# A change to a kernel

A Trainium2 kernel in Tile. Each change is traced through the code before it is run; then its result is given, and at the end why.

## The inputs

From the reference program:

~~~python
D_MODEL = 1024
BATCH = 1
SEQ = 512
DEPTH = 1
POOL_WINDOWS = (2, 4, 8, 16)
N_POOL_GROUPS = len(POOL_WINDOWS)
POOL_WIDTH = D_MODEL
POOL_GROUP = POOL_WIDTH // N_POOL_GROUPS
HEAD_DIM = 64
N_Q_HEADS = D_MODEL // HEAD_DIM
N_KV_HEADS = 2
GQA_GROUP = N_Q_HEADS // N_KV_HEADS
WINDOW = 128
BLOCK = 128
ROPE_DIM = HEAD_DIM // 4
ROPE_THETA = 500000.0
Q_WIDTH = N_Q_HEADS * HEAD_DIM
KV_WIDTH = N_KV_HEADS * HEAD_DIM
D_FF = 2816
CONV_WIDTH = 3
EPS = 1e-6
IN_WIDTH = POOL_WIDTH + Q_WIDTH + 2 * KV_WIDTH + 2 * D_MODEL
N_META = 16
GRID_W = 64
DN_HEADS = 4
DN_HEAD_DIM = 128
DN_WIDTH = DN_HEADS * DN_HEAD_DIM
DN_CHUNK = 64
CONV_W = 5
AT_Q_HEADS = 8
AT_KV_HEADS = 2
AT_HEAD_DIM = 64
AT_WIDTH = AT_Q_HEADS * AT_HEAD_DIM
AT_KV_WIDTH = AT_KV_HEADS * AT_HEAD_DIM
Q_BLOCK = 128
ROPE_THETA_2 = 10000.0
ROPE_AXIS_DIM = AT_HEAD_DIM // 2
D_FF_2 = 4 * D_MODEL
MIX_WIDTH = DN_WIDTH + AT_WIDTH
IN_COLS = 4 * DN_WIDTH + 4 * DN_HEADS + AT_WIDTH + 2 * AT_KV_WIDTH
def setup_inputs(seed=0):
    out = dict(first_inputs(seed))
    for name, value in second_inputs(seed + 1).items():
        if name != "x":
            out[name + "_2"] = value
    return out
def setup_inputs(seed=0):
    import zlib
    import numpy as np
    out = dict(_drawn_inputs(seed))
    spreads = {}
    factors = {'q_norm': 8.0,
     'k_norm': 8.0,
     'sinks': 53.69,
     'conv_b': 3.098,
     'dn_out_norm_2': 11.736,
     'q_norm_2': 24.29,
     'k_norm_2': 24.654,
     'norm_mix_pre_2': 2.869,
     'norm_mix_post_2': 4.116,
     'norm_mlp_pre_2': 15.132,
     'norm_mlp_post_2': 57.929}
    for name, (base, spread) in spreads.items():
        noise = np.random.default_rng([zlib.crc32(name.encode()), seed]).standard_normal(out[name].shape)
        drawn = base * np.exp(spread * noise) if base else spread * noise
        out[name] = __import__('jax').numpy.asarray(drawn.astype(out[name].dtype))
    for name, factor in factors.items():
        out[name] = (out[name] * factor).astype(out[name].dtype)
    return out
~~~

## The kernel

This version passes the check below. Parts that the changes do not touch are left out, as marked.

~~~python
from contextlib import ExitStack
import numpy as np
import concourse.bass as bass
import concourse.tile as tile
from concourse import mybir
F32 = mybir.dt.float32
F32R = mybir.dt.float32r
BF16 = mybir.dt.bfloat16
I32 = mybir.dt.int32
AF = mybir.ActivationFunctionType
ALU = mybir.AluOpType
AX = mybir.AxisListType
PSUM = bass.MemoryType.PSUM
P = 128
D = 1024
NT = 512
NM = 16
# ... lines 18 to 22 left out
def build(tc, I, O, dbg=None):
    nc = tc.nc
    V, S, G, T = nc.vector, nc.scalar, nc.gpsimd, nc.tensor
    es = ExitStack()
    cst = es.enter_context(tc.tile_pool(name="cst", bufs=1))
# ... lines 28 to 30 left out
    sm = es.enter_context(tc.tile_pool(name="sm", bufs=2))
# ... lines 32 to 43 left out
    def bank(name, tag="mm"):
        tag = banks["n"].get("is", {}).get(tag, tag)
        if tag not in banks["n"]:
            turn[tag] = turn.get(tag, 0) + 1
            tag = tag[turn[tag] % len(tag)]
        return banks["pool"].tile([P, 512], F32, name=name, tag=tag, bufs=banks["n"][tag])
# ... lines 50 to 62 left out
    def split(src, hi, lo, eng=None):
        S.copy(hi, src)
        (eng or V).tensor_tensor(lo, src, hi.bitcast(F32), ALU.subtract)
# ... lines 66 to 71 left out
        for _ in range(3):
# ... lines 73 to 89 left out
    at1 = at1_es.enter_context(tc.tile_pool(name="at1", bufs=1))
    ident = cst.tile([P, P], F32, name="ident")
# ... lines 92 to 108 left out
    def bcast(ap, shape):
        return ap.to_broadcast(list(shape))
    def norm_rows(acc, dim, name, meta=False, bc=None, tiles=range(4)):
# ... lines 112 to 131 left out
        if meta:
            dm = sm.tile([NM, NM], F32, name=f"dm_{name}", tag="dm", bufs=1)
            V.tensor_scalar(dm, ident[:NM, :NM], r[:NM, nt:n], None, ALU.mult)
            pm = bank(f"nm_{name}", "pv")
# ... lines 136 to 146 left out
        S.activation(hh, src, AF.Copy, scale=g)
        V.scalar_tensor_tensor(hl, src, g, hh.bitcast(F32), ALU.mult, ALU.subtract)
    def norm_cols(xs, gname, name):
        hs, ls = [], []
        acc = at(f"acc{name}", "acc")
        for k in range(KD):
            hh, hl = at(f"{name}h{k}", "Ah", F32R), at(f"{name}l{k}", "Al", F32R)
# ... lines 154 to 178 left out
    for k in range(KD):
        xt = at(f"x{k}", "X")
        nc.sync.dma_start(xt, I["xT"][:, k])
        hh, hl = at(f"h1h{k}", "Ah", F32R), at(f"h1l{k}", "Al", F32R)
# ... lines 183 to 211 left out
        for kq in range(4):
# ... lines 213 to 223 left out
        for kq in range(2):
# ... lines 225 to 288 left out
        S.activation(out, z, AF.Tanh, bias=hb[:, t:t + 1], scale=0.5)
# ... lines 290 to 310 left out
    def a1_s(n):
# ... lines 312 to 320 left out
        for hp in range(4):
            ps = bank(f"s{i}_{kv}_{hp}", "s")
            for j in range(2):
                h = hp * 2 + j
# ... lines 325 to 328 left out
            for j in range(2):
                h = hp * 2 + j
# ... lines 331 to 333 left out
        for h in range(8):
            S.activation(sb[:, h, :nk], sb[:, h, :nk], AF.Exp, bias=ng[:, h:h + 1], accum_out=dn[:, h:h + 1])
        V.tensor_tensor(es_, sink[:, hs], mx, ALU.subtract)
        S.activation(es_, es_, AF.Exp)
# ... lines 338 to 343 left out
    def a1_v(n):
# ... lines 345 to 350 left out
        for kt in kts:
            tok = i - 1 + kt
            c = (kt - k0) * P
            for par in range(2):
                ps = bank(f"pt{i}_{kv}_{kt}_{par}", "tu")
                for j in range(4):
                    T.transpose(ps[:, j * P:j * P + P], sb[:, 2 * j + par, c:c + P], ident)
                ph = at1.tile([P, 512], F32R, name=f"ph{i}_{kv}_{kt}_{par}", tag="ph", bufs=2)
                pl = at1.tile([P, 512], F32R, name=f"pl{i}_{kv}_{kt}_{par}", tag="pl", bufs=2)
                split(ps, ph, pl)
# ... lines 361 to 372 left out
    for g in range(4):
        pdh, pdl = [], []
        for t in (2 * g, 2 * g + 1):
            ps = proj_cols(I["w_u"][t], f"u{t}", h1h, h1l)
            u = at1.tile([P, 16 + NT], F32, name=f"pu{t}", tag="pu", bufs=3)
            G.memset(u[:, :16], 0.0)
# ... lines 379 to 381 left out
            while w < (2 << g):
                s2 = at1.tile([P, 16 + NT], F32, name=f"ps{t}_{w}", tag="pu", bufs=3)
                G.tensor_tensor(s2[:, w:], s[:, w:], s[:, :16 + NT - w], ALU.add)
                if 2 * w < (2 << g):
                    G.memset(s2[:, :w], 0.0)
# ... lines 387 to 390 left out
            V.scalar_tensor_tensor(pd, s[:, 16:], 1.0 / w, u[:, 16:], ALU.mult, ALU.subtract)
            V.tensor_tensor(pd[:, :n], s[:, 16:16 + n], invcnt[:, g, :n], ALU.mult)
            V.tensor_tensor(pd[:, :n], pd[:, :n], u[:, 16:16 + n], ALU.subtract)
            hh = at1.tile([P, NT], F32R, name=f"pdh{t}", tag="pdh", bufs=2)
            hl = at1.tile([P, NT], F32R, name=f"pdl{t}", tag="pdl", bufs=2)
            split(pd, hh, hl)
            pdh.append(hh)
            pdl.append(hl)
# ... lines 399 to 404 left out
        for d in range(2):
            t = 2 * g + d
            ps = bank(f"pm{t}")
# ... lines 408 to 410 left out
            a = at(f"ap{t}", "X")
            S.activation(a, ps, AF.Copy, scale=hps[:, t:t + 1])
# ... lines 413 to 416 left out
    for t in range(8):
        V.tensor_tensor(ap_[t], ap_[t], gat[t // 4][:, t % 4], ALU.add)
        hh, hl = at(f"mh{t}", "Ah", F32R), at(f"ml{t}", "Al", F32R)
        split(ap_[t], hh, hl)
        mh.append(hh)
        ml.append(hl)
    at1_es.close()
    x1 = []
    for t in range(8):
        ps = proj_cols(I["w_out"][t], f"wo{t}", mh, ml)
        xt = at(f"xr{t}", "X")
# ... lines 428 to 432 left out
    f1 = f1_es.enter_context(tc.tile_pool(name="f1", bufs=1))
# ... lines 434 to 437 left out
    def up_conv(t):
        nup[0] += 1
        ps = proj_cols(I["w_up"][t], f"up{t}", h2h, h2l, tag=("mm", "s", "mm", "t", "mm", "s", "u")[nup[0] % 7])
# ... lines 441 to 444 left out
        S.activation(y, u[:, 2:], AF.Identity, bias=vcol("conv_b", t), scale=vcol("conv_w", 88 + t))
# ... lines 446 to 448 left out
    for hf in range(2):
        sh, sl = [], []
        for j in range(11):
# ... lines 452 to 455 left out
            S.activation(th, yg, AF.Tanh, scale=0.5)
# ... lines 457 to 459 left out
            hl = f1.tile([P, NT], F32R, name=f"fl{t}", tag="fl", bufs=11)
            split(th, hh, hl, G)
            sh.append(hh)
            sl.append(hl)
# ... lines 464 to 466 left out
    f1_es.close()
    x2 = x1
    dump("x2", x2)
    if dbg == "b1":
        bank_es[0].close()
        es.close()
# ... lines 473 to 477 left out
    set_banks("ps2", **{t: 1 for t in "abcuxyzv"}, **{"is": {"mm": "abc", "s": "xyz", "pv": "v"}})
    p_es = ExitStack()
    dp = p_es.enter_context(tc.tile_pool(name="dp", bufs=1))
    a_es = ExitStack()
    a2 = a_es.enter_context(tc.tile_pool(name="a2", bufs=1))
# ... lines 483 to 491 left out
    G.memset(zero, 0.0)
# ... lines 493 to 497 left out
    V.tensor_reduce(accm[:, 0:NM], msq, AX.X, ALU.add)
    uh, ul = [], []
    for k in range(KD):
        g = vcol("norm_mix_pre", k)
        hh, hl = at(f"uh{k}", "Ah", F32R, NM + NT), at(f"ul{k}", "Al", F32R, NM + NT)
        scaled_split(mt[:, k], g, hh[:, :NM], hl[:, :NM])
        scaled_split(x2[k], g, hh[:, NM:], hl[:, NM:])
        uh.append(hh)
        ul.append(hl)
# ... lines 507 to 510 left out
    def proj_rows2(kvp):
# ... lines 512 to 514 left out
        pss = [bank(f"pa{kvp}_{i}", "sssu"[i] if kvp else ("mm", "mm", "mm", "u")[i]) for i in range(4)]
        if kvp:
            pss.append(bank("pa_m", "pv"))
        for kq in range(KD // kper):
            wh, wl = wload(I["w_aqkv"][4 * kvp + kq], WU, f"aqkv{kvp}_{kq}")
            for kk in range(kper):
                k = kq * kper + kk
                c = slice(kk * ncol, kk * ncol + ncol)
                for i, (t0, n) in enumerate(tl):
                    t = slice(t0, t0 + n)
                    mm3(pss[i][:n, :ncol], uh[k][:, t], ul[k][:, t], wh[:, c], wl[:, c], k == 0, k == KD - 1)
        for i, (t0, n) in enumerate(tl):
            S.activation(akv[:n, i] if kvp else aq[i][:n, :ncol], pss[i][:n, :ncol], AF.Copy, scale=ru[:n, i:i + 1])
# ... lines 528 to 530 left out
    for a in (0, 128, 256):
        G.memset(v2[:, :, a:a + 64], 0.0)
    def norm_rope2(E, pool, i0, ni, z, n, nh, w, scale, name):
        m = ni * nh
        qd = pool.tile([P, m, 2, 64], F32, name=f"qe{name}", tag=f"qe{m}", bufs=1)[:n]
        q0 = qd[:, :, 0]
        q4 = q0.rearrange("p (i h) d -> p i h d", i=ni)
        S.activation(q4, z, AF.Square)
        ss = sm.tile([P, 8], F32, name=f"ss2{name}", tag="ss")[:n, :m]
        V.tensor_reduce(ss, q0, AX.X, ALU.add)
        V.tensor_scalar(ss, ss, 1.0 / 64, EPS, ALU.mult, ALU.add)
        r = rsqrt(ss, m, f"2{name}", parts=n)
        if scale != 1.0:
            V.tensor_scalar(r, r, scale, None, ALU.mult)
        E.tensor_tensor(z, z, bcast(r.rearrange("p (i h) -> p i h", i=ni)[:, :, :, None], [n, ni, nh, 64]), ALU.mult)
        E.tensor_tensor(z, z, bcast(w[:n, None, None, :], [n, ni, nh, 64]), ALU.mult)
        if i0 is None:
            V.tensor_copy(q4, z)
        else:
            z6 = z.rearrange("p i h (a b f) -> p i h a b f", a=2, b=2)
            q6 = q4.rearrange("p i h (a b f) -> p i h a b f", a=2, b=2)
            for a in range(2):
                t1 = pool.tile([P, 2, ni, nh, 16], F32, name=f"rt2{name}", tag=f"rt2{m}", bufs=2)
                xa, xb = z6[:, :, :, a, 0], z6[:, :, :, a, 1]
                cs = bcast(tab[:, i0:i0 + ni, None, a * 16:a * 16 + 16], [P, ni, nh, 16])
                sn = bcast(tab[:, i0:i0 + ni, None, 32 + a * 16:48 + a * 16], [P, ni, nh, 16])
# ... lines 557 to 560 left out
                E.tensor_tensor(q6[:, :, :, a, 0], q6[:, :, :, a, 0], t1[:, 0], ALU.subtract)
                E.tensor_tensor(q6[:, :, :, a, 1], q6[:, :, :, a, 1], t1[:, 1], ALU.add)
        S.copy(qd[:, :, 1], q0)
        return qd.rearrange("p h a d -> p h (a d)")
    def kv_prep2():
        for i in range(5):
            n = toks[i][1]
            S.copy(vmid(v2, i, n), akv[:n, i, 128:256].rearrange("p (v d) -> p v d", d=64))
        kd = norm_rope2(V, a2, 0, 4, akv[:, :4, :128].rearrange("p i (h d) -> p i h d", d=64), P, 2, wqk2[:, 1], 1.0, "k")
        km = norm_rope2(V, a2, None, 1, akv[:NM, 4:, :128].rearrange("p i (h d) -> p i h d", d=64), NM, 2, wqk2[:, 1], 1.0, "m")
        for kv in range(2):
            ps = bank(f"k2t{kv}", "s")
            for i in range(4):
                T.transpose(ps[:, i * P:i * P + P], kd[:, i * 2 + kv], ident)
            split(ps, kh2[kv][:, :NT], kl2[kv][:, :NT])
        ps = bank("k2tm", "s")
        for kv in range(2):
            T.transpose(ps[:, kv * NM:kv * NM + NM], km[:, kv], ident[:NM, :NM])
        for kv in range(2):
            split(ps[:, kv * NM:kv * NM + NM], kh2[kv][:, NT:], kl2[kv][:, NT:])
    def proj528(w, name, M=P, tags=("mm", "mm")):
        wh, wl = wload(w, 8 * M, name)
        out = []
        for a in range(2):
            ps = bank(f"pd{a}_{name}", tags[a])[:M, :264]
            t = slice(a * 264, a * 264 + 264)
            for k in range(KD):
                c = slice(k * M, k * M + M)
# ... lines 589 to 596 left out
    rq = dp.tile([P, 4, 4], F32, name="rq")
    dns = [(h, w) for h in range(4) for w in "kqv"]
    DT = [("mm", "mm"), ("mm", "s"), ("mm", "mm"), ("s", "mm")]
    def dn_conv(n):
# ... lines 601 to 605 left out
        u = a2.tile([P, 532], F32, name=f"cu_{name}", tag="cu", bufs=2)
# ... lines 607 to 617 left out
        S.activation(y, u[:, c0 + 2:c0 + 2 + nn], AF.Copy, scale=vcol("conv_w_2", 24 + t))
        for j in (0, 1, 3, 4):
            V.scalar_tensor_tensor(y, u[:, c0 + j:c0 + j + nn], vcol("conv_w_2", 12 * j + t), y, ALU.mult, ALU.add)
        S.activation(u[:, c0:c0 + nn], y, AF.Tanh, scale=0.5)
        V.scalar_tensor_tensor(y, u[:, c0:c0 + nn], 1.0, y, ALU.add, ALU.mult)
        cv[n] = y
    def dn_rows(n):
# ... lines 625 to 628 left out
        if w == "v":
            ps = bank(f"tr_v{h}", "s")
            for c in range(4):
                T.transpose(ps[:, c * P:c * P + P], y[:, NM + c * P:NM + c * P + P], ident)
            pm = bank(f"trm_v{h}", "pv")
            T.transpose(pm[:NM, :P], y[:, :NM], ident)
            vt[h] = dp.tile([P, 4, P], F32, name=f"vt{h}", tag="vt", bufs=4)
            for c in range(4):
                S.activation(vt[h][:, c], ps[:, c * P:c * P + P], AF.Copy, scale=sk[h][:, c:c + 1])
            S.activation(vtm[:, h], pm[:NM, :P], AF.Copy, scale=sk[h][:NM, 4:5])
# ... lines 639 to 642 left out
        for a, x in ((0, k[:, NM:]), (5, y)):
            ps = bank(f"tr_{a}{h}", "su"[a // 5])
            sq = at(f"lq{a}{h}", "sq")
            for c in range(4):
                s = slice(c * P, c * P + P)
                T.transpose(ps[:, s], x[:, s], ident)
            for c in range(4):
                s = slice(c * P, c * P + P)
                S.activation(sq[:, s], ps[:, s], AF.Square, scale=0.5, accum_out=t[:, a + c:a + c + 1])
            if a == 0 and h < 2:
                kt[h] = kts0[:, h]
                S.copy(kt[h], ps)
        pm = bank(f"trm_k{h}", "pv")
        T.transpose(pm[:NM, :P], k[:, :NM], ident)
        S.copy(ktm[:, h], pm[:NM, :P])
        S.activation(sq[:NM, :P], ktm[:, h], AF.Square, scale=0.5, accum_out=t[:NM, 4:5])
# ... lines 659 to 662 left out
        V.tensor_scalar(rq[:, :, h], r[:, 5:9], 0.5 * P ** -0.5, None, ALU.mult)
        V.scalar_tensor_tensor(t[:, :5], r[:, :5], 0.25, r[:, :5], ALU.mult, ALU.mult)
        b = beta.rearrange("p c (d h) -> p c d h", d=2)[:, :, :, h]
        V.tensor_tensor(b, b, bcast(t[:, :5, None], [P, 5, 2]), ALU.mult)
    proj_rows2(1)
    kv_prep2()
    pa, pb = proj528(I["w_ab"], "ab", M=16)
# ... lines 670 to 672 left out
    ab = a2.tile([P, 5, 16], F32, name="ab")
    V.memset(ab[:, 4], 0.0)
    ps = bank("abt", "pv")
    for c in range(4):
        T.transpose(ps[:, c * 16:c * 16 + 16], abT[:, NM + c * P:NM + c * P + P], ident[:16, :16])
    T.transpose(ps[:NM, 64:80], abT[:, :NM], ident[:16, :16])
    V.tensor_copy(ab[:, :4], ps[:, :64].rearrange("p (c e) -> p c e", c=4))
    V.tensor_copy(ab[:NM, 4], ps[:NM, 64:80])
    beta = dp.tile([P, 5, 8], F32, name="beta")
    S.activation(beta, ab[:, :, 0:8], AF.Tanh, scale=0.5)
    V.tensor_scalar(beta, beta, 0.5, 0.5, ALU.mult, ALU.add)
    gx, ge, gs, pl = (a2.tile([P, 5, 8], F32, name=f"g{n}") for n in "xesp")
    ga = a2.tile([P, 8], F32, name="ga")
    V.tensor_tensor(gx, ab[:, :, 8:16], bcast(dt_b[:, None, :], [P, 5, 8]), ALU.add)
    V.tensor_scalar(ge, gx, 0.0, 2.0, ALU.min, ALU.mult)
    V.tensor_tensor(ge, ge, gx, ALU.subtract)
    S.activation(ge, ge, AF.Exp)
# ... lines 690 to 698 left out
    V.tensor_scalar(gx, gx, 0.0, None, ALU.max)
    V.scalar_tensor_tensor(gx, pl, 2.0, gx, ALU.mult, ALU.add)
    S.activation(ga, a_log, AF.Exp)
    V.tensor_scalar(ga, ga, -1.0, None, ALU.mult)
    V.tensor_tensor(gx, gx, bcast(ga[:, None, :], [P, 5, 8]), ALU.mult)
    gr = a2.tile([P, 2, 4, 4], F32, name="gr")
    V.tensor_copy(gr, gx.rearrange("p c (d h) -> p d c h", d=2)[:, :, :4])
    grh, grl = (dp.tile([P, 2, 4, 4], F32R, name=f"gr{n}") for n in "hl")
    split(gr, grh, grl)
# ... lines 708 to 710 left out
    T.matmul(ps[:NM, 32:40], mask[0][:NM, :NM], gx[:NM, 4], start=True, stop=True)
# ... lines 712 to 714 left out
    egc = dp.tile([P, 2, 4, 4], F32, name="egc")
    egn = dp.tile([P, 2, 4, 4], F32, name="egn")
    gn = dp.tile([P, 2, 4, 4], F32, name="gn")
    V.tensor_scalar(gn, gc, -1.0, None, ALU.mult)
    S.activation(egc, gn, AF.Exp, scale=-1.0)
    V.tensor_scalar(egn, egc, -1.0, None, ALU.mult)
# ... lines 721 to 723 left out
    def a2_q(n):
        i, kv = items2[n]
        z = aq[i][:, kv * 256:kv * 256 + 256].rearrange("p (i h d) -> p i h d", i=1, d=64)
        qd = norm_rope2(G, dp, i, 1, z, P, 4, wqk2[:, 0], 0.125, f"q{i}_{kv}")
        ps = bank(f"q2t{i}_{kv}", "s")
        for j in range(4):
            T.transpose(ps[:, j * P:j * P + P], qd[:, j], ident)
        q = qst2[:, n % 2]
        S.copy(q, ps)
        V.tensor_tensor(q[64:128], ps[64:128], q[64:128].bitcast(F32), ALU.subtract)
        q2[n] = q
    sb2, pv2 = {}, {}
    def a2_scores(m):
# ... lines 737 to 742 left out
        for j in range(2):
            for hf in range(2):
                def piece(j=j, hf=hf):
                    ps = bank(f"s2{m}_{j}_{hf}", "s")[:, :264]
                    c = slice(hf * 264, hf * 264 + 264)
# ... lines 748 to 750 left out
                    V.tensor_tensor_reduce(sb[:, j, c], ps, bcast(zero, [P, 264]), 1.0, st[:, 0, j:j + 1] if hf else NEG,
                                           ALU.add, ALU.max, st[:, hf, j:j + 1])
                    if hf:
                        V.tensor_scalar(st[:, 2, j:j + 1], st[:, 1, j:j + 1], -1.0, None, ALU.mult)
                        S.activation(sb[:, j], sb[:, j], AF.Exp, bias=st[:, 2, j:j + 1], accum_out=st[:, 3, j:j + 1])
# ... lines 756 to 761 left out
    def a2_values(m):
# ... lines 763 to 769 left out
        for kt_ in range(5):
            def piece(kt_=kt_):
                nk = toks[kt_][1]
                ps = bank(f"p2t{m}_{kt_}", "s")[:, :256]
                for j in range(2):
                    T.transpose(ps[:nk, j * P:j * P + P], sb[:, j, kt_ * P:kt_ * P + nk], ident)
                p_ = dp.tile([P, 256], F32, name=f"p2{m}_{kt_}", tag="p2", bufs=4)[:nk]
                S.copy(p_, ps[:nk])
                T.matmul(pv, v2[:nk, kt_, a:a + 128], p_, start=par == 0 and kt_ == 0, stop=par == 1 and kt_ == 4)
            yield piece
    def a2_out(m):
        n, par = divmod(m, 2)
        if par:
            i, kv = items2[n]
            S.copy(aq[i][:, kv * 256:kv * 256 + 256], pv2[n])
    def a2_step(st):
        ps, pv = (list(a2_scores(st)) if st < 16 else []), (list(a2_values(st - 1)) if st else [])
# ... lines 787 to 798 left out
    V.tensor_copy(identb, ident)
    maskr = dp.tile([P, 2, P], F32R, name="maskr")
    S.copy(maskr.rearrange("p d i -> p (d i)"), mk2)
    V.tensor_scalar(maskb.rearrange("p d i -> p (d i)"), mk2, 1.0, -NEG, ALU.subtract, ALU.mult)
    aq = [at(f"aq{i}", "X") for i in range(4)]
    proj_rows2(0)
    def silu_z(h):
        ps = proj_cols(I["w_dn"][12 + h], f"z{h}", [u[:, NM:] for u in uh], [u[:, NM:] for u in ul])
        z = a2.tile([P, NT], F32, name=f"sz{h}", tag="sz", bufs=1)
        V.tensor_tensor(z, ps, rubc[:, NM:], ALU.mult)
        th = at(f"zt{h}", "sq")
        S.activation(th, z, AF.Tanh, scale=0.5)
        V.scalar_tensor_tensor(z, th, 1.0, z, ALU.add, ALU.mult)
        nc.sync.dma_start(szd[h], z)
    def dn_z(n):
        if n in ZAT:
            silu_z(ZAT.index(n))
    skewed(12, dn_conv, dn_rows, dn_z)
    prio3 = tc.cur_priority
    tc.cur_priority = prio3 + A2P
    a2_q(0)
    for st in range(17):
        if st % 2 == 0 and st < 14:
            a2_q(st // 2 + 1)
        a2_step(st)
    tc.cur_priority = prio3
# ... lines 825 to 836 stand in the diff
    gl = dp.tile([P, 2, 4, 4], F32, name="gl")
    ew = d2.tile([P, 2, 4, 4], F32, name="ew")
    egl = d2.tile([P, 2, 4, 4], F32, name="egl")
    bew = d2.tile([P, 2, 4, 4], F32, name="bew")
# ... lines 841 to 852 stand in the diff
            T.matmul(pq[:, s], kT[h][:, sk], qT[h][:, s], start=True, stop=True)
# ... lines 854 to 860 stand in the diff
                T.matmul(pg[:, c * P:c * P + P], bcast(g[:, d, c, h:h + 1], [P, P]), maskr[:, d], start=False, stop=n == 1 and c == 3)
        last = P - 1 if d == 0 else 0
        V.tensor_copy(gl[:, d, :, h], c4(pg)[:, :, last])
        em = at(f"mT{nm}", "Al")
        for c in range(4):
            s = slice(c * P, c * P + P)
            S.activation(em[:, s], pg[:, s], AF.Exp, bias=gn[:, d, c, h:h + 1])
        mT[h, d] = em
    def g_dir(h, d):
        pk, pq = gram[h]
        nm = f"{h}_{d}"
        m_ = mT[h, d]
        qk_ = at(f"qkd{nm}", "Ah")
        V.tensor_tensor(qk_, pq, m_, ALU.mult)
        qkd[h, d] = qk_
# ... lines 876 to 886 stand in the diff
        V.tensor_tensor(dgm, bcast(ident[:NM, None, :NM], [NM, 8, NM]), bcast(gcm[:, :, None], [NM, 8, NM]), ALU.mult)
        T.matmul(pm[:NM, 128:256], ones[:NM, :NM], dgm.rearrange("p a i -> p (a i)"), start=True, stop=True)
        gb = pm[:NM, 128:256].rearrange("p (a i) -> p a i", a=8)
        V.tensor_tensor(ewm, gb[:, :, NM - 1], gcm, ALU.subtract)
        dm = dgm
        S.activation(ewm, ewm, AF.Exp)
        V.tensor_tensor(ewm, ewm, beta[:NM, 4], ALU.mult)
        V.tensor_tensor(dm, gb, bcast(gcm[:, :, None], [NM, 8, NM]), ALU.subtract)
        V.tensor_scalar(dm, dm, 0.0, None, ALU.min)
# ... lines 896 to 963 stand in the diff
            pt = bank(f"kr{h}", "ua"[hp])
            for c in range(4):
                T.transpose(pt[:, c * P:c * P + P], kT[h][:, NM + c * P:NM + c * P + P], ident)
# ... lines 967 to 979 stand in the diff
        um = d2.tile([NM, P], F32, name=f"um{h}_{d}", tag="um", bufs=2)
        V.tensor_scalar(um, pt[:NM, 128:256], ewm[:, a:a + 1], None, ALU.mult)
        T.matmul(pt[:, 256:384], ktm[:, h], um, start=True, stop=True)
        SS[h, d] = ssl[d][:, h]
        S.copy(SS[h, d], pt[:, 256:384])
    def inv_start(h):
# ... lines 986 to 992 stand in the diff
        if l == 0:
            Y[h, d] = at(f"Y{h}_{d}", "X" if h < 2 else "Al")
        if l < 2:
            V.transpose(Y[h, d], x_)
            return
        pt = bank(f"yt{h}_{d}", tag4(h, d))
        for c in range(4):
            s = slice(c * P, c * P + P)
            T.transpose(pt[:, s], x_[:, s], ident)
        S.copy(Y[h, d], pt)
    bts = {}
    def inv_b(h, d, l):
        nm = f"{h}_{d}_{l}"
        al = d2.tile([P, NT], F32, name=f"al{nm}", tag="cx", bufs=4)
        G.tensor_tensor(c4(al), c4(mT[h, d]), bcast(mlev[d][l][:, None, :], [P, 4, P]), ALU.mult)
        pb = bank(f"lb{nm}", tag4(h, d))
        for c in range(4):
            s = slice(c * P, c * P + P)
            T.matmul(pb[:, s], al[:, s], X[h, d][:, s], start=True, stop=True)
        bt = at(f"bt{nm}", "sq")
        S.copy(bt, pb)
        bts[h, d] = bt
    def inv_x(h, d, l):
        x_, y_, bt = X[h, d], Y[h, d], bts[h, d]
        px = bank(f"lx{h}_{d}_{l}", tag4(h, d))
        for c in range(4):
            s = slice(c * P, c * P + P)
            if l < 2:
                T.matmul(px[:, s], y_[:, s], bt[:, s], start=True, stop=True)
            else:
# ... lines 1023 to 1028 stand in the diff
    def slot(k):
        turns2[k] += 1
        return csl[k][:, turns2[k] % csl[k].shape[1]]
    def chain(h, d, st, pc):
        c = st if d == 0 else 3 - st
        s = slice(c * P, c * P + P)
        s_ = SS[h, d]
        q = [pc[:, j * P:j * P + P] for j in range(4)]
        mm = [T.matmul(q[0], kT[h][:, NM + c * P:NM + c * P + P], s_, start=True, stop=True)]
        r_ = slot("r")
        V.scalar_tensor_tensor(r_, q[0], egn[:, d, c, h:h + 1], vt[h][:, c], ALU.mult, ALU.add)
        mm.append(T.matmul(q[1], Y[h, d][:, s], r_, start=True, stop=True))
        vn = slot("vn")
        if st < 3:
            w_ = slot("w")
            V.tensor_scalar(w_, q[1], bew[:, d, c, h:h + 1], None, ALU.mult)
        S.activation(vn, q[1], AF.Copy, scale=beta[:, c, d * 4 + h:d * 4 + h + 1])
        if st < 3:
            mm.append(T.matmul(q[2], kt[h][:, s], w_, start=True, stop=True))
        mm.append(T.matmul(q[3], qT[h][:, s], s_, start=True, stop=True))
        mm.append(T.matmul(q[0], qkd[h, d][:, s], vn, start=True, stop=True))
        if st < 3:
            V.scalar_tensor_tensor(s_, s_, egl[:, d, c, h:h + 1], q[2], ALU.mult, ALU.add)
        o = O_[h][:, s]
        t = o if st < 2 else slot("o")
        S.activation(t, q[3], AF.Copy, scale=egq[:, d, c, h:h + 1])
        if st > 1:
            G.tensor_tensor(o, o, t, ALU.add)
        t = slot("o")
        S.activation(t, q[0], AF.Copy, scale=rq[:, c, h:h + 1])
        G.tensor_tensor(o, o, t, ALU.add)
        return mm
    mixh, mixl, zt = [None] * 8, [None] * 8, {}
    def finish(hp, cs):
        nm = f"{hp}_{cs.start}"
        hc = [(hh, c) for hh in range(2) for c in range(2)]
        o_ = [c4(O_[2 * hp + hh])[:, cs][:, c] for hh, c in hc]
        sq = at(f"oq{nm}", "sq").rearrange("p (a i) -> p a i", a=4)
        t = sm.tile([P, 4], F32, name=f"os{nm}", tag="os")
        for a in range(4):
            S.activation(sq[:, a], o_[a], AF.Square, scale=P ** -0.5, accum_out=t[:, a:a + 1])
        V.tensor_scalar(t, t, EPS, None, ALU.add)
        r = rsqrt(t, 4, f"o{nm}", fam="o")
        V.tensor_scalar(r, r, 0.5, None, ALU.mult)
        pt = bank(f"ot{nm}", "v").rearrange("p (h c i) -> p h c i", h=2, c=2)
        for a, (hh, c) in enumerate(hc):
            S.activation(o_[a], o_[a], AF.Copy, scale=r[:, a:a + 1])
            T.transpose(pt[:, hh, c], o_[a], ident)
        for hh in range(2):
            h = 2 * hp + hh
            z = zt[h, cs == OUTER]
            V.scalar_tensor_tensor(z, pt[:, hh], vcol("dn_out_norm", 0), z, ALU.mult, ALU.mult)
            split(z, c4(mixh[h])[:, cs], c4(mixl[h])[:, cs], G)
        if dbg is not None and "dn" in O:
            for hh in range(2):
                h = 2 * hp + hh
                nc.sync.dma_start(c4(O["dn"][h * P:h * P + P])[:, cs], zt[h, cs == OUTER])
    OUTER, INNER = slice(0, 4, 3), slice(1, 3)
    def attention_part():
        for t in range(4, 8):
            mixh[t] = d4.tile([P, NT], F32R, name=f"xh{t}")
            mixl[t] = at(f"xl{t}", "Al", F32R)
# ... lines 1091 to 1118 stand in the diff
    for h in range(2, 4):
        O_[h] = d2.tile([P, NT], F32, name=f"O{h}", tag="cx", bufs=4)
    for a in range(4):
        for j, cs in enumerate((INNER, OUTER)):
            zt[a, j] = z2[:, a, j] if a < 2 else dp.tile([P, 256], F32, name=f"zz{a}_{j}", tag="p2", bufs=4)
            zt[a, j] = zt[a, j].rearrange("p (c i) -> p c i", c=2)
            nc.sync.dma_start(zt[a, j], c4(szd[a])[:, cs])
        mixh[a] = dp.tile([P, NM + NT], F32R, name=f"xh{a}", tag="k2", bufs=4)[:, :NT]
    for a in range(2):
        xl = dp.tile([P, 2, NM + NT], F32R, name=f"xl{a}", tag="sb2", bufs=2)
        mixl[2 * a], mixl[2 * a + 1] = xl[:, 0, :NT], xl[:, 1, :NT]
    for st in range(4):
        for h in range(2):
            for d in range(2):
                chain(h, d, st, bank(f"ca{h}_{d}_{st}", "cu"[d]))
    finish(0, INNER)
    finish(0, OUTER)
    order2 = (1, 2, 0, 3)
    atags = {1: "xy", 2: "za", 0: "bc", 3: "uv"}
    cols2 = [slice(0, NT), slice(NT, D)]
    pss, nmm = {}, {}
    def wout2(k, name="", free=None):
# ... lines 1141 to 1145 left out
        for j, c in enumerate(cols2):
            split(raw[:, c], free[0][j], free[1][j], G)
# ... lines 1148 to 1152 left out
    def mix_mm(w, k, i, hv):
# ... lines 1154 to 1156 left out
        t = slice(i * P, i * P + P)
# ... lines 1158 to 1165 left out
    h3 = [at(f"h3{t}", "X") for t in range(8)]
# ... lines 1167 to 1169 left out
    for st in range(4):
        for h in range(2, 4):
            for d in range(2):
                mms += chain(h, d, st, bank(f"ca{h}_{d}_{st}", "abcu"[h % 2 * 2 + d]))
# ... lines 1174 to 1181 left out
    for n, m in enumerate(fill):
# ... lines 1183 to 1188 left out
    def mix_norm(i):
        for hv in range(2):
            S.activation(at(f"mq{i}_{hv}", "bc"), pss[i, hv], AF.Square, scale=D ** -0.5, accum_out=ssm[:, i, hv:hv + 1])
        t = dp.tile([P, 1], F32, name=f"ms{i}", tag="ms", bufs=2)
        V.scalar_tensor_tensor(t, ssm[:, i, 0:1], EPS, ssm[:, i, 1:2], ALU.add, ALU.add)
        r = rsqrt(t, 1, f"m{i}", fam="m", pool=dp)
        for hv in range(2):
            m = at(f"mr{i}_{hv}", "sq")
            S.activation(m, pss[i, hv], AF.Copy, scale=r)
            pt = bank(f"mt{i}_{hv}", atags[i][hv])
            for j in range(4):
                T.transpose(pt[:, j * P:j * P + P], m[:, j * P:j * P + P], ident)
            for j in range(4):
                x = h3[hv * 4 + j][:, i * P:i * P + P]
                V.scalar_tensor_tensor(x, pt[:, j * P:j * P + P], vcol("norm_mix_post", hv * 4 + j), x, ALU.mult, ALU.add)
# ... lines 1204 to 1209 left out
    w1h = d2.tile([P, 2, NT], F32R, name="w1h", tag="x", bufs=2)
    w2l = dp.tile([P, 2, NT], F32R, name="w2l", tag="kts", bufs=1)
    w2h = [d2.tile([P, NT], F32R, name=f"w2h{j}", tag="cx", bufs=4) for j in range(2)]
# ... lines 1213 to 1223 left out
    d_es.close()
    p_es.close()
    f_es = ExitStack()
    f2 = f_es.enter_context(tc.tile_pool(name="f2", bufs=1))
# ... lines 1228 to 1231 left out
    def relu2(t, ps):
# ... lines 1233 to 1237 left out
        split(s_, sh[t], sl[t])
    wts = [wload(I["w_up2"][t], WU, f"up2{t}") for t in range(3)]
    pss = [bank(f"up2{t}", "xyz"[t]) for t in range(3)]
    for cs in (INNER, OUTER):
        for (wh, wl), ps in zip(wts, pss):
            for k in range(KD):
                w = slice(k * P, k * P + P)
# ... lines 1245 to 1247 left out
    set_banks("ps3", mm=8)
# ... lines 1249 to 1251 left out
    def h3_rows(i, hv):
        ps = bank(f"h3r{i}_{hv}")
        for t in range(4):
            T.transpose(ps[:, t * P:t * P + P], h3[hv * 4 + t][:, i * P:i * P + P], ident)
        c = slice(hv * NT, hv * NT + NT)
        S.copy(h3r[:, i, c], ps)
# ... lines 1258 to 1260 left out
    def finish_rows(i, hv, ps):
        c = cols2[hv]
        V.tensor_tensor(fo[:, i, c], ps, fo[:, i, c], ALU.add)
        S.activation(at(f"foq{i}_{hv}", "sq"), fo[:, i, c], AF.Square, scale=D ** -0.5, accum_out=ssf[:, i, hv:hv + 1])
        (V if i == 3 and hv else G).tensor_tensor(fo[:, i, c], fo[:, i, c], gpost[:, c], ALU.mult)
# ... lines 1266 to 1273 left out
    for p_, (k0, nk, kl) in enumerate(PASSES):
# ... lines 1275 to 1287 left out
        pss = [[bank(f"wd2{p_}_{i}_{hv}", "mm") for hv in range(2)] for i in range(4)]
        def part(w, j, i, hv):
            t, c = slice(i * P, i * P + P), cols2[hv]
# ... lines 1291 to 1298 left out
        for i in range(4):
            for hv in range(2):
# ... lines 1301 to 1303 left out
                if p_ == 0:
                    S.copy(f_, pss[i][hv])
# ... lines 1306 to 1309 left out
    f_es.close()
    bank_es[0].close()
    es.close()
# ... lines 1313 to 1319 left out
    for _ in range(4):
# ... lines 1321 to 1341 left out
def cols(v):
    return v.reshape(-1, P).T
def wtiles(w):
    k, n = w.shape
    return np.ascontiguousarray(w.reshape(k // P, P, n // P, P).transpose(2, 1, 0, 3).reshape(n // P, P, k))
def layout(inp):
    f = np.float32
    A = {}
    A["ident"] = np.eye(P, dtype=f)
    A["xT"] = np.ascontiguousarray(inp["x"][0].T.reshape(8, P, NT).transpose(1, 0, 2))
    A["pos"] = np.ascontiguousarray(inp["positions"].reshape(4, P).T)
    vec = np.zeros((P, NVEC), f)
    for n in ("attn_norm", "b_gate", "pool_scale", "ffn_norm", "conv_b", "conv_w"):
        c = cols(inp[n][0].reshape(-1))
        vec[:, VEC[n]:VEC[n] + c.shape[1]] = c
    ic = np.zeros((4, 16), f)
    for g in range(4):
        ic[g] = f(1) / np.minimum(np.arange(16) + 1, 2 << g).astype(f)
    vec[:, VEC["invcnt"]:VEC["invcnt"] + 64] = ic.reshape(1, 64)
    for n in ("norm_mix_pre", "norm_mix_post", "norm_mlp_pre", "dn_out_norm"):
        c = cols(inp[n + "_2"][0].reshape(-1))
        vec[:, VEC[n]:VEC[n] + c.shape[1]] = c
    c = cols(inp["conv_w_2"][0].reshape(-1))
    vec[:, VEC["conv_w_2"]:VEC["conv_w_2"] + 60] = c
    A["vec"] = vec
    i = np.arange(P)[:, None]
    j = np.arange(P)[None]
    mask = np.concatenate([np.where(j > i, 0, NEG), np.where(j <= i, 0, NEG)], 1).astype(f)
    freq = (500000.0 ** (-np.arange(0, 16, 2) / 16)).astype(f)
    wqk = np.concatenate([inp["q_norm"], inp["k_norm"]], 1)
    A["c1"] = np.concatenate([mask, np.broadcast_to(freq, (P, 8)), np.broadcast_to(wqk, (P, 128)),
                              np.broadcast_to(inp["sinks"], (P, 16))], 1).astype(f)
    w = inp["w_in"][0]
    units = []
    for cb in range(2):
        wc = w[:, 1024 + cb * 512:1024 + cb * 512 + 512].reshape(4, 2, P, 512)
        units.append(wc.transpose(0, 2, 1, 3).reshape(4, P, 1024))
    wc = w[:, 2048:2304].reshape(2, 4, P, 256)
    units.append(wc.transpose(0, 2, 1, 3).reshape(2, P, 1024))
    A["w_qkv"] = np.ascontiguousarray(np.concatenate(units, 0))
    A["w_u"] = wtiles(w[:, :1024])
    A["w_gate"] = wtiles(w[:, 2304:])
    wp = inp["w_pool"][0].reshape(4, 2, P, 2, P).transpose(0, 3, 2, 1, 4)
    A["w_pool"] = np.ascontiguousarray(wp.reshape(2, 4, P, 256).transpose(0, 2, 1, 3).reshape(2, P, 1024))
    A["w_out"] = wtiles(inp["w_out"][0])
    A["w_up"] = wtiles(inp["w_up"][0])
    A["w_down"] = wtiles(inp["w_down"][0])
    A["metaT"] = np.ascontiguousarray(inp["meta_tokens_2"].T.reshape(8, P, 16).transpose(1, 0, 2))
    w = inp["w_in_2"][0]
    A["w_dn"] = wtiles(w[:, :2048])
    A["w_ab"] = np.ascontiguousarray(w[:, 2048:2064].reshape(8, P, 16).transpose(1, 0, 2).reshape(P, 128))
    wq = w[:, 2064:2576].reshape(4, 2, P, 512).transpose(0, 2, 1, 3).reshape(4, P, 1024)
    wkv = w[:, 2576:2832].reshape(2, 4, P, 256).transpose(0, 2, 1, 3).reshape(2, P, 1024)
    A["w_aqkv"] = np.ascontiguousarray(np.concatenate([wq, wkv], 0))
    A["w_out2"] = np.ascontiguousarray(inp["w_out_2"][0].reshape(8, P, D))
    A["w_up2"] = wtiles(inp["w_up_2"][0])
    A["w_down2"] = np.ascontiguousarray(inp["w_down_2"][0].reshape(32, P, D))
    A["gpost"] = np.ascontiguousarray(np.broadcast_to(inp["norm_mlp_post_2"], (P, D)))
    tri = [(j >= i), (j <= i)]
    ms = [tri[0], tri[1]]
    for d in range(2):
        for l in (16, 32, 64):
            lo_, up_ = (i, j) if d == 0 else (j, i)
# ... lines 1405 to 1411 stand in the diff
    tab = np.concatenate([np.cos(ang.astype(np.float64)), np.sin(ang.astype(np.float64))], 1).astype(f)
    tab = tab.reshape(4, P, 64).transpose(1, 0, 2).reshape(P, 256)
    bc = np.broadcast_to
    wqk2 = np.concatenate([inp["q_norm_2"], inp["k_norm_2"]], 1)
# ... lines 1416 to 1422 stand in the diff
    from concourse.bass_utils import run_bass_kernel_spmd
    arrays = {"in_" + k: a for k, a in layout({k: np.asarray(v) for k, v in inputs.items()}).items()}
    nc = bacc.Bacc("TRN2", target_bir_lowering=False, num_devices=1)
    I = {k[3:]: nc.dram_tensor(k, a.shape, mybir.dt.from_np(a.dtype), kind="ExternalInput").ap() for k, a in arrays.items()}
    O = {"out": nc.dram_tensor("out_0", (4, P, D), F32, kind="ExternalOutput").ap()}
    with tile.TileContext(nc, schedule_with_timeline_sim=True) as tc:
        build(tc, I, O)
    r = run_bass_kernel_spmd(nc, [arrays], core_ids=[0])
    return r.results[0]["out_0"].reshape(1, NT, D)
~~~

## The check

Each version is built for the chip and then run in the instruction-level simulator with its race detector on. The run must end, and the outputs must be finite and agree with the reference within bounds. A version can fail by a data race, a semaphore race, a deadlock, NaN or inf, wrong values, a read of memory that it has not written, or a refusal by the build. The simulator fills memory that was never written with NaN and refuses most reads of bytes that still belong to an earlier tile. Tile gives a tile its slot at its first write; tiles of one tag take their slots in the order in which the code first writes them, while other ready work may be reordered; a deadlock over slots is found when the kernel is built.

## Change 1, to the kernel above

~~~diff
--- before.py
+++ after.py
@@ -825,12 +825,12 @@
     a_es.close()
     d_es = ExitStack()
     d2 = d_es.enter_context(tc.tile_pool(name="d2", bufs=1))
-    c3 = d2.tile([P, 920], F32, name="c3")
+    c3 = d2.tile([P, 936], F32, name="c3")
     nc.scalar.dma_start(c3, I["c3"])
     mlev = [[c3[:, (d * 3 + l) * P:(d * 3 + l) * P + P] for l in range(3)] for d in range(2)]
     blk1 = c3[:, 768:896]
     dmask = c3[:, 896:904]
-    d16 = c3[:, 904:920]
+    e2 = c3[:, 904:936].rearrange("p (s d) -> p s d", d=2)
     esel = [wp.tile([P, 8, P], F32R, name=f"esel{a}", tag="wh", bufs=3) for a in range(2)]
     s_es = ExitStack()
     d3 = s_es.enter_context(tc.tile_pool(name="d3", bufs=1))
@@ -841,12 +841,15 @@
     mT, qkd, X, Y, SS = {}, {}, {}, {}, {}
     def cb(t):
         return t.rearrange("p (c b i) -> p c b i", c=4, b=8)
-    NI = (24, 16)
-    cc = [d3.tile([P, NI[d], 16], F32, name=f"cc{d}") for d in range(2)]
-    xc = [d2.tile([P, NI[d], 16], F32, name=f"xc{d}") for d in range(2)]
+    NI = 12
+    XW = NI * 16 + 16
+    cc = [d3.tile([P, 2, NI, 16], F32, name=f"cc{p}") for p in range(2)]
+    xc = [d3.tile([P, 2 * XW + 32], F32, name=f"xc{p}") for p in range(2)]
     gram = {}
+    def gtag(h):
+        return "abcu" if h < 2 else "cu"
     def g_mm(h):
-        pk, pq = bank(f"kk{h}", "mm"), bank(f"kq{h}", "mm")
+        pk, pq = bank(f"kk{h}", gtag(h)), bank(f"kq{h}", gtag(h))
         for c in range(4):
             s, sk = slice(c * P, c * P + P), slice(NM + c * P, NM + c * P + P)
             T.matmul(pk[:, s], kT[h][:, sk], kT[h][:, sk], start=True, stop=True)
@@ -854,7 +857,7 @@
         gram[h] = pk, pq
     def g_decay(h, d):
         nm = f"{h}_{d}"
-        pg = bank(f"gb{nm}", "u" if h and d == 0 else "mm")
+        pg = bank(f"gb{nm}", gtag(h))
         T.matmul(c4(pg), identb, bcast(maskb[:, d, None, :], [P, 4, P]), start=True, stop=False)
         for c in range(4):
             for n, g in enumerate((grl, grh)):
@@ -876,11 +879,11 @@
         for c in range(4):
             s = slice(c * P, c * P + P)
             V.scalar_tensor_tensor(m_[:, s], pk[:, s], beta[:, c, d * 4 + h:d * 4 + h + 1], m_[:, s], ALU.mult, ALU.mult)
-        cx = d2.tile([P, NT], F32, name=f"cx{nm}", tag="cx", bufs=4)
+        cx = d3.tile([P, NT], F32, name=f"cx{nm}", tag="gx", bufs=2)
         G.tensor_tensor(cb(cx), cb(m_), bcast(dmask[:, None, :, None], [P, 4, 8, 16]), ALU.mult)
-        V.tensor_reduce(cc[d][:, h * 4:h * 4 + 4], cx.rearrange("p (c b i) -> p c i b", c=4, b=8), AX.X, ALU.add)
+        V.tensor_reduce(cc[h // 2][:, d, h % 2 * 4:h % 2 * 4 + 4], cx.rearrange("p (c b i) -> p c i b", c=4, b=8), AX.X, ALU.add)
     def meta_chunk():
-        pm = bank("mg", "u")
+        pm = bank("mg", "abcu")
         dgm = d3.tile([NM, 8, NM], F32, name="dgm")
         for h in range(4):
             T.matmul(pm[:NM, h * NM:h * NM + NM], kT[h][:, :NM], kT[h][:, :NM], start=True, stop=True)
@@ -896,68 +899,12 @@
         S.activation(dm, dm, AF.Exp)
         V.tensor_tensor(dm, dm, bcast(maskr[:NM, 0, :NM].bitcast(F32)[:, None], [NM, 8, NM]), ALU.mult)
         V.tensor_tensor(dm, dm, bcast(beta[:NM, 4, :, None], [NM, 8, NM]), ALU.mult)
-        V.memset(cc[0][:, 16:24], 0.0)
-        for d in range(2):
-            V.tensor_tensor(cc[0][:NM, 16 + d * 4:20 + d * 4], pm[:NM, :64].rearrange("p (h i) -> p h i", h=4),
-                            dm[:, d * 4:d * 4 + 4], ALU.mult)
+        for p in range(2):
+            G.memset(cc[p][:, :, 8:], 0.0)
+            for d in range(2):
+                V.tensor_tensor(cc[p][:NM, 0, 8 + d * 2:10 + d * 2], pm[:NM, p * 32:p * 32 + 32].rearrange("p (h i) -> p h i", h=2),
+                                dm[:, d * 4 + p * 2:d * 4 + p * 2 + 2], ALU.mult)
     ewm = d2.tile([NM, 8], F32, name="ewm")
-    for h in range(5):
-        for d in range(2):
-            if h < 4:
-                g_decay(h, d)
-        if h < 4:
-            g_mm(h)
-        for d in range(2):
-            if h > 0:
-                g_dir(h - 1, d)
-    meta_chunk()
-    rng = [[slice(j + 1, 16) for j in range(16)], [slice(0, j) for j in range(16)]]
-    order = [[15 - s for s in range(16)], list(range(16))]
-    chl, sub = {}, {}
-    def subst_split(d):
-        ni = NI[d]
-        ch = d3.tile([P, ni, 16], F32R, name=f"ch{d}")
-        cl = d3.tile([P, ni, 16], F32R, name=f"cl{d}")
-        split(cc[d], ch, cl)
-        chl[d] = [t.rearrange("p a i -> p (a i)") for t in (ch, cl)]
-        sub[d] = (cc[d], d3.tile([P, ni], F32, name=f"sx{d}"))
-        j = order[d][0]
-        V.tensor_copy(xc[d][:, :, j], bcast(d16[:, j:j + 1], [P, ni]))
-    arj = {}
-    def subst_row(s, d):
-        j, ni = order[d][s], NI[d]
-        ch, cl = chl[d]
-        pr = bank(f"ar{d}_{j}", "mm")[:, :ni * 16]
-        T.matmul(pr, esel[j // 8][:, j % 8], cl, start=True, stop=False)
-        T.matmul(pr, esel[j // 8][:, j % 8], ch, start=False, stop=True)
-        a = d3.tile([P, ni * 15], F32, name=f"arr{d}_{j}", tag=f"arr{d}", bufs=2)[:, :ni * s]
-        a = a.rearrange("p (a i) -> p a i", a=ni)
-        S.copy(a, pr.rearrange("p (a i) -> p a i", a=ni)[:, :, rng[d][j]])
-        arj[d, s] = a
-    def subst_step(s, d):
-        j = order[d][s]
-        pt, sx = sub[d]
-        V.tensor_tensor(pt[:, :, :s], xc[d][:, :, rng[d][j]], arj[d, s], ALU.mult)
-        V.tensor_reduce(sx, pt[:, :, :s], AX.X, ALU.add)
-        V.tensor_scalar(xc[d][:, :, j], sx, -1.0, d16[:, j:j + 1], ALU.mult, ALU.add)
-    for j in (14, 1, 13, 2, 12, 3, 11, 4, 10, 5, 9, 6, 8, 7, 15, 0):
-        S.activation(esel[j // 8][:, j % 8], blk1, AF.Copy, scale=d16[:, j:j + 1])
-    for d in range(2):
-        subst_split(d)
-    for s in range(1, 17):
-        for d in range(2):
-            if s < 16:
-                subst_row(s, d)
-            if s > 1:
-                subst_step(s - 1, d)
-    egq = egc
-    V.tensor_tensor(egq, egc, bcast(rq[:, None], [P, 2, 4, 4]), ALU.mult)
-    V.tensor_tensor(ew, gl, gn, ALU.add)
-    S.activation(ew, ew, AF.Exp)
-    S.activation(egl, gl, AF.Exp)
-    V.tensor_tensor(bew, ew, beta[:, :4].rearrange("p c (d h) -> p d c h", d=2), ALU.mult)
-    s_es.close()
-    d4 = d_es.enter_context(tc.tile_pool(name="d4", bufs=1))
     def k_rows(hp):
         kts = d2.tile([P, 2, NT], F32, name=f"kts{hp}", tag="x", bufs=2)
         for h in (2 * hp, 2 * hp + 1):
@@ -967,13 +914,13 @@
             kt[h] = kts[:, h % 2]
             S.copy(kt[h], pt)
     def tag4(h, d):
-        return ("abcu", "abab")[h // 2][h % 2 * 2 + d]
+        return "ab"[d]
     O_ = {}
     ssl = [at(f"ssl{d}", t).rearrange("p (h v) -> p h v", h=4) for d, t in enumerate(("acc", "bc"))]
     def meta_state(h, d):
         a = d * 4 + h
         pt = bank(f"mx{h}_{d}", tag4(h, d))
-        T.transpose(pt[:NM, :NM], xc[0][:NM, 16 + a], ident[:NM, :NM])
+        T.transpose(pt[:NM, :NM], xc[h // 2][:NM, (8 + d * 2 + h % 2) * 16:(9 + d * 2 + h % 2) * 16], ident[:NM, :NM])
         ym = d2.tile([NM, NM], F32, name=f"ym{h}_{d}", tag="ym", bufs=4)
         V.tensor_copy(ym, pt[:NM, :NM])
         T.matmul(pt[:NM, 128:256], ym, vtm[:, h], start=True, stop=True)
@@ -986,7 +933,7 @@
         x_ = d2.tile([P, 2, NT], F32, name=f"X{h}", tag="x", bufs=2)
         for d in range(2):
             X[h, d] = x_[:, d]
-            G.tensor_tensor(cb(X[h, d]), bcast(xc[d][:, h * 4:h * 4 + 4, None, :], [P, 4, 8, 16]),
+            G.tensor_tensor(cb(X[h, d]), bcast(xc[h // 2][:, d * XW + h % 2 * 64:d * XW + h % 2 * 64 + 64].rearrange("p (c i) -> p c i", i=16)[:, :, None], [P, 4, 8, 16]),
                             bcast(dmask[:, None, :, None], [P, 4, 8, 16]), ALU.mult)
     def inv_t(h, d, l):
         x_ = X[h, d]
@@ -1023,6 +970,81 @@
                 T.matmul(px[:, s], bt[:, s], y_[:, s], start=True, stop=True)
         t = x_ if l < 2 else y_
         V.tensor_tensor(t, t, px, ALU.subtract)
+    def inverses(hp):
+        ins_ = [(h, d) for h in (2 * hp, 2 * hp + 1) for d in range(2)]
+        for a in ins_:
+            inv_t(*a, 0)
+        for l in range(3):
+            for g in (ins_[:2], ins_[2:]):
+                for a in g:
+                    inv_b(*a, l)
+                for a in g:
+                    inv_x(*a, l)
+            if l < 2:
+                for a in ins_:
+                    inv_t(*a, l + 1)
+        return ins_
+    def tail_cols(t, s):
+        x = XW - 16 + s
+        return t[:, 16 - s:16 - s + 2 * x].rearrange("p (d x) -> p d x", d=2)[:, :, :NI * 16].rearrange("p d (a i) -> p d a i", i=16)[:, :, :, :s]
+    def one_col(t, s):
+        x = XW - 15 + 2 * s
+        return t[:, 15 - s:15 - s + 2 * x].rearrange("p (d x) -> p d x", d=2)[:, :, :NI * 16].rearrange("p d (a i) -> p d a i", i=16)[:, :, :, 0]
+    def subst(p):
+        ch, cl = (d3.tile([P, 2, NI, 16], F32R, name=f"c{n}{p}") for n in "hl")
+        split(cc[p], ch, cl)
+        xp, sx = cc[p], d3.tile([P, 2, NI], F32, name=f"sx{p}")
+        V.tensor_copy(one_col(xc[p], 0), bcast(e2[:, 0, :, None], [P, 2, NI]))
+        rows = {}
+        def row(s):
+            pr = bank(f"ar{p}_{s}", gtag(2 * p))
+            for d, j in enumerate((15 - s, s)):
+                n = (NI, 8)[d] * 16
+                o = pr[:, d * XW:d * XW + n]
+                for k, c in enumerate((cl, ch)):
+                    T.matmul(o, esel[j // 8][:, j % 8], c[:, d].rearrange("p a i -> p (a i)")[:, :n], start=k == 0, stop=k == 1)
+            rows[s] = pr
+        def step(s):
+            V.tensor_tensor(xp[:, :, :, :s], tail_cols(xc[p], s), tail_cols(rows[s], s), ALU.mult)
+            V.tensor_reduce(sx, xp[:, :, :, :s], AX.X, ALU.add)
+            V.tensor_tensor(one_col(xc[p], s), bcast(e2[:, s, :, None], [P, 2, NI]), sx, ALU.subtract)
+        row(1)
+        for s in range(1, 16):
+            if s < 15:
+                row(s + 1)
+            step(s)
+    def g_pair(p):
+        for h in range(2 * p, 2 * p + 3):
+            if h < 2 * p + 2:
+                for d in range(2):
+                    g_decay(h, d)
+                g_mm(h)
+            if h > 2 * p:
+                for d in range(2):
+                    g_dir(h - 1, d)
+    for j in (14, 1, 13, 2, 12, 3, 11, 4, 10, 5, 9, 6, 8, 7, 15, 0):
+        S.activation(esel[j // 8][:, j % 8], blk1, AF.Copy, scale=e2[:, j, 1:2])
+    g_pair(0)
+    meta_chunk()
+    subst(0)
+    for h in range(2):
+        inv_start(h)
+    inverses(0)
+    g_pair(1)
+    subst(1)
+    for h in range(4):
+        for d in range(2):
+            meta_state(h, d)
+    for h in (2, 3):
+        inv_start(h)
+    egq = egc
+    V.tensor_tensor(egq, egc, bcast(rq[:, None], [P, 2, 4, 4]), ALU.mult)
+    V.tensor_tensor(ew, gl, gn, ALU.add)
+    S.activation(ew, ew, AF.Exp)
+    S.activation(egl, gl, AF.Exp)
+    V.tensor_tensor(bew, ew, beta[:, :4].rearrange("p c (d h) -> p d c h", d=2), ALU.mult)
+    s_es.close()
+    d4 = d_es.enter_context(tc.tile_pool(name="d4", bufs=1))
     csl = {"r": dp.tile([P, 4, P], F32, name="csr", tag="dg", bufs=2), "vn": dp.tile([P, 4, P], F32, name="csv", tag="dg", bufs=2),
            "w": d4.tile([P, 3, P], F32, name="csw"), "o": d4.tile([P, 4, P], F32, name="cso")}
     turns2 = {"r": 0, "vn": 0, "w": 0, "o": 0}
@@ -1091,28 +1113,8 @@
         for i in range(4):
             for t in range(4):
                 split(aq[i][:, t * P:t * P + P], mixh[4 + t][:, i * P:i * P + P], mixl[4 + t][:, i * P:i * P + P], G)
-    def inverses(hp):
-        ins_ = [(h, d) for h in (2 * hp, 2 * hp + 1) for d in range(2)]
-        for h in (2 * hp, 2 * hp + 1):
-            inv_start(h)
-        for a in ins_:
-            inv_t(*a, 0)
-        for l in range(3):
-            for g in (ins_,) if hp == 0 else (ins_[:2], ins_[2:]):
-                for a in g:
-                    inv_b(*a, l)
-                for a in g:
-                    inv_x(*a, l)
-            if l < 2:
-                for a in ins_:
-                    inv_t(*a, l + 1)
-        return ins_
-    for h in range(4):
-        for d in range(2):
-            meta_state(h, d)
     for h in range(2):
         O_[h] = d4.tile([P, NT], F32, name=f"O{h}")
-    inverses(0)
     inverses(1)
     k_rows(1)
     z2 = d2.tile([P, 2, 2, 256], F32, name="zz", tag="x", bufs=2)
@@ -1405,7 +1407,8 @@
             ms.append((i // (2 * l) == j // (2 * l)) & (lo_ // l % 2 == 0) & (up_ // l % 2 == 1))
     blk = (i // 16 == j // 16)
     dmask = (i // 16 == np.arange(8)[None])
-    d16 = (i % 16 == np.arange(16)[None])
+    d16 = (i % 16 == np.arange(16)[None]).astype(f)
+    d16 = np.stack([d16[:, ::-1], d16], 2).reshape(P, 32)
     t = np.arange(NT)
     fr = (10000.0 ** (-np.arange(16) / 16)).astype(f)
     ang = np.concatenate([(t // 64).astype(f)[:, None] * fr, (t % 64).astype(f)[:, None] * fr], 1)
@@ -1416,7 +1419,7 @@
     A["c2"] = np.ascontiguousarray(np.concatenate(
         [m.astype(f) for m in ms[:2]] + [tab, bc(wqk2, (P, 128)),
          bc(inp["a_log_2"].reshape(1, 8), (P, 8)), bc(inp["dt_bias_2"].reshape(1, 8), (P, 8))], 1))
-    A["c3"] = np.ascontiguousarray(np.concatenate([m.astype(f) for m in ms[2:]] + [blk.astype(f), dmask.astype(f), d16.astype(f)], 1))
+    A["c3"] = np.ascontiguousarray(np.concatenate([m.astype(f) for m in ms[2:]] + [blk.astype(f), dmask.astype(f), d16], 1))
     return A
 def kernel(**inputs):
     import concourse.bacc as bacc
~~~

### Trace

**Step 1. The diff, hunk by hunk.**
- `c3` goes from 920 to 936 columns, and `e2` replaces `d16` as a `[P, 16, 2]` view.
- `cc` becomes two `[P, 2, 12, 16]` tiles, one per head pair. `xc` becomes two `[P, 448]` tiles and moves from `d2` to `d3`. `gtag` gives banks "abcu" or "cu".
- `g_mm` and `g_decay` take their banks from `gtag`.
- `g_dir` takes `cx` from tag "gx" (2 slots) and reduces into `cc[h // 2]`. `meta_chunk` uses "abcu".
- Meta blocks go to `cc[p][:NM, 0, 8:12]` after a memset of `cc[p][:, :, 8:]`. The old substitution and its drivers are removed.
- `tag4` becomes "ab"[d]. `meta_state` and `inv_start` index the new `xc`.
- `inverses`, `tail_cols`, `one_col`, `subst` and `g_pair` are added with a new order, and the old `inverses` is removed.
- The host stacks `d16` reversed and forward.

**Step 2. Host constants.** 768 + 128 + 8 + 32 = 936 columns. `np.stack([d16[:, ::-1], d16], 2)` gives e2[s, 0] = d16[15-s] and e2[s, 1] = d16[s]. The selector scale `e2[:, j, 1:2]` is d16[j], as before. These agree.

**Step 3. Do the skewed views of `xc` land right?** XW = 12*16 + 16 = 208.
- `tail_cols`, s = 1: x = 193, slice 15..401, so the d bases are 15 and 208. Direction 0 reads column 15 of each block and direction 1 reads column 0.
- s = 8: x = 200, bases 8 and 208, so columns 8..15 and 0..7.
- s = 15: x = 207, bases 1 and 208, end 415.
- `one_col`, s = 0: x = 193, bases 15 and 208. At s = 15: x = 223, bases 0 and 223 = 208 + 15, end 446 of 448.

The columns match the old `rng` and `order`, and nothing leaves the tile.

**Step 4. Is every element of `cc[p]` written before `split`?** `g_dir` writes items 0..7 of both directions: `h % 2 * 4` gives 0 and 4. The memset covers items 8..11 of both directions. The meta products cover 16 partitions of direction 0. All 12 items are defined in both directions. The GpSimd memset touches only SBUF, which is legal.

**Step 5. Is every `xc` element defined before it is read?** Step s reads the columns of earlier steps only, and `one_col(xc[p], s)` writes all 12 items of both directions on each trip. Column 0 of the order comes from the `tensor_copy` before `row(1)`. This closes for SBUF.

**Step 6. Does the PSUM row tile cover what `step` reads?** The writer is:
`n = (NI, 8)[d] * 16`, then `o = pr[:, d * XW:d * XW + n]`.
- d = 0: n = 192, so columns 0..191 are written.
- d = 1: n = 128, so columns 208..335 are written.

The reader is `tail_cols(rows[s], s)`, whose view ends in `[:, :, :NI * 16]`, 192 columns for both directions.
- At s = 1, direction 1 reads 208 + 16a for a = 0..11, that is 208, 224, ..., 384.
- The reads at 336, 352, 368 and 384 (a = 8..11) fall outside both matmul outputs.
- At s = 8 it reads 336..343, 352..359, 368..375 and 384..391.
- At s = 15 it reads 336..350 and likewise up to 398.

**Step 7. Could something else write those columns?** `pr` is a fresh `bank(f"ar{p}_{s}", ...)` tile, and its only writers are the two directions' matmuls. There is no memset of `pr`. The zeros in `cc[1st or 2nd][:, 1, 8:]` reach `cl` and `ch`, but direction 1's moving operand stops at `[:, :n]` = 128, so those zeros never reach PSUM. `start=True` does not help either: the Trainium skill's PSUM page states that the first matmul clears only the written bits, and bytes it does not write keep their old data. The bank slots were used by `gb`, `kk`, `kq` and `mg` tiles, so the bytes still belong to an earlier tile.

**Step 8. Is the junk harmless in value?** Items 8..11 of direction 1 only go to `xp`, `sx` and the same items of `xc`. `meta_state` reads `(8 + d * 2 + h % 2) * 16` <= 176, inside direction 0. `inv_start` reads items 0..7. Stale values would therefore not reach the output, but the read itself is still of bytes that this tile never wrote. It occurs at `step(1)` of `subst(0)`, on every schedule.

**Step 9. Operands of `step`.** The multiply has one SBUF and one PSUM input, and its output `xp` is in SBUF. The reduce and subtract are in SBUF. VectorE may take one PSUM tensor, so this is legal. Matmul outputs of 192 and 128 fp32 lie in one bank. The second group's start clears direction 0's bits only after its `ch` matmul was issued, and that group accumulates no further.

**Step 10. Slots in `g_pair(1)` on two banks.** The "cu" turns are u, c, u, c: `gb2_0` u, `gb2_1` c, `kk2` u, `kq2` c, `gb3_0` u. `gb3_0` must await `kk2`, whose readers in `g_dir(2, d)` stand later in the code. Do these need `gb3`? `g_dir(2, d)` reads `kk2`, `kq2`, `mT[2, d]` and `beta`, none of which comes from head 3, and it takes no c or u slot. VectorE work that is ready can go ahead, so no cycle is seen. The slot counts of "Ah", "Al" and "sq" stand in lines left out.

**Step 11. "x" and "cx" slots.** `X2` and `X3` need the slots of `X0` and `X1`, last read in `inv_b(..., 2)` of `inverses(0)`, which does not depend on pair 1. `xc` in `d3` is last read by `meta_state` and `inv_start(2)`, `inv_start(3)`, all before `s_es.close()`.

**Step 12. Space.** Printed `d3` tiles: cc 3072 + xc 3584 + ch/cl 6144 + sx about 192 + gx 4096 + dgm 512 = 17600 bytes, while `d2` loses 2560 of `xc` and gains 64. `d4` shows xh 8192 + csw 1536 + cso 2048 + O 4096 = 15872. The old peak above the common part was 2560 + 15872 = 18432, and the new one is 64 + 17600 = 17664. The full total cannot be formed, but the printed growth stays below the old peak.

**Step 13. Weighing.** The one fault found is the read of columns 336..398 of each row bank. It is certain by the index arithmetic and is met first at `step(1)`. Its values are dead, but the stated simulator refuses such a read. The forecast is a refused read of stale PSUM.

Verdict before the run: it reads memory that it has not written, or goes out of bounds (chance of passing: 10 in 100).

### Result

The version read memory that it had not written, or went out of bounds.

~~~text
RuntimeError: Attempt to read data for psum tensor ar0_1_9110 (id: 439) accessed memory that's potentially conflicting with
  - gb1_1_9020 (line 49, 
~~~

## Trying a fix

Step 6 found it. `ar0_1` is the row tile of `row(1)` in `subst(0)`, bank tile 10 of "abcu"; `gb1_1` is tile 6, so both use one bank. Columns 336 to 384 still hold `gb1_1`. Direction 1's matmuls must write all 12 items; `cc[p]` already has their zeros.

~~~diff
--- before.py
+++ after.py
@@ -1000,5 +1000,5 @@
             pr = bank(f"ar{p}_{s}", gtag(2 * p))
             for d, j in enumerate((15 - s, s)):
-                n = (NI, 8)[d] * 16
+                n = NI * 16
                 o = pr[:, d * XW:d * XW + n]
                 for k, c in enumerate((cl, ch)):
~~~

Direction 1 now writes columns 208 to 399, which covers the highest read, 398, inside the 512-column bank. Its extra items multiply the zeros of the memset, so they stay finite and unused. No tile or slot is added. Columns 192 to 207 remain unwritten, but no view reads them. The risk left is a fault hidden behind this one. Chance of passing: 80 in 100.

The patched version passed the check.

The pass confirms that the unwritten columns of direction 1 were the fault; the patched version was not run on a chip. The patch cures it, giving up only the 128-column write: each direction-1 row matmul now takes 64 more columns. "must write all 12 items" is too strong, since cutting direction 1's read to items 0..7, with direction 0 still reading all 12, would also close the fault. No other printed place shows the slip.

## Why change 1 failed

The deciding rule is the one stated under the check: most reads of bytes that still belong to an earlier tile are refused, whether or not the result is used. Before the change each direction had its own row tile, cut to `[:, :ni * 16]`, and both matmuls wrote all of it before `S.copy` read it.

On a chip (not run) the stale values would reach only items 8..11 of direction 1 in `xp`, `sx` and `xc`. `meta_state` and `inv_start` never read those items, so by the code only the checker objects.

The trace in hindsight. The forecast was right. Steps 6 and 7 decided it: the write width of direction 1 against the 12-block read, and the absence of any other writer of `pr`. Within the span 336..398, only columns 351, 367 and 383 are never read over all s. Step 7 named a set of former owners including `gb`; the printed part of the message names one of them, `gb1_1`. That the version of change 1 was built and reached the simulator settles the doubts over slots in step 10, over "x" slots in step 11 and over space in step 12. Of these, the slots of "Ah", "Al" and "sq" and the full space total rested on left-out lines.

To carry over. When two directions are merged into one strided read of a PSUM tile, compare the columns each matmul writes with the columns the common view reads, even where the extra results are never used.
